# A change to a kernel

A Trainium2 kernel in raw Bass. Each change is traced through the code before it is run; then its result is given, and at the end why.

## The inputs

From the reference program:

~~~python
D_MODEL = 2048
BATCH = 1
SEQ = 256
DEPTH = 1
MEM_LEN = 256
A_HEADS = 6
A_HEAD_DIM = 128
A_KV_RANK = 256
IDX_HEADS = 16
IDX_DIM = 64
TOPK_MAX = 256
Q_BLOCK = 128
B_HEADS = 12
B_KV_HEADS = 2
B_HEAD_DIM = 64
WINDOW = 128
BAND_BLOCK = 128
C_HEADS = 4
C_HEAD_DIM = 128
NUM_BUCKETS = 32
MAX_DISTANCE = 128
EPS = 1e-6
A_WIDTH = A_HEADS * A_HEAD_DIM
B_WIDTH = B_HEADS * B_HEAD_DIM
B_KV_WIDTH = B_KV_HEADS * B_HEAD_DIM
C_WIDTH = C_HEADS * C_HEAD_DIM
N_BRANCH = 3
IN_SIZES = (A_WIDTH, A_KV_RANK, IDX_HEADS * IDX_DIM, IDX_DIM, IDX_HEADS, A_WIDTH,
            B_WIDTH, B_KV_WIDTH, B_KV_WIDTH, B_WIDTH,
            C_WIDTH, C_WIDTH,
            N_BRANCH * D_MODEL)
IN_COLS = sum(IN_SIZES)
N_META = 16
POOL_WIDTH = D_MODEL // 2
POOL_WINDOWS = (2, 4, 8, 16)
N_POOL_GROUPS = len(POOL_WINDOWS)
POOL_GROUP_DIM = POOL_WIDTH // N_POOL_GROUPS
CONV_WIDTH = D_MODEL // 2
CONV_KERNEL = 31
D_FF = 4 * D_MODEL
IN_COLS_2 = POOL_WIDTH + 2 * CONV_WIDTH + 2 * D_MODEL
def setup_inputs(seed=0):
    out = dict(first_inputs(seed))
    for name, value in second_inputs(seed + 1).items():
        if name != "x":
            out[name + "_2"] = value
    return out
def setup_inputs(seed=0):
    import zlib
    import numpy as np
    out = dict(_drawn_inputs(seed))
    spreads = {}
    factors = {'norm_g': 2.907,
     'kv_norm_g': 8.0,
     'idx_k_ln_g': 4.277,
     'idx_k_ln_b': 7.786,
     'q_norm_a': 8.0,
     'k_norm_a': 8.0,
     'q_norm_b': 8.0,
     'k_norm_b': 8.0,
     'sinks_b': 200.0,
     'mem_norm_g': 8.0,
     'q_norm_c': 8.0,
     'k_norm_c': 8.0,
     'gate_bias': 8.0,
     'b_dw_2': 200.0,
     'conv_ln_b_2': 200.0,
     'meta_2': 6.211,
     'g_pre_mix_2': 8.0,
     'pool_scale_2': 8.0,
     'conv_ln_g_2': 64.0,
     'g_post_mix_2': 8.0,
     'g_pre_mlp_2': 8.0,
     'g_post_mlp_2': 8.0}
    for name, (base, spread) in spreads.items():
        noise = np.random.default_rng([zlib.crc32(name.encode()), seed]).standard_normal(out[name].shape)
        drawn = base * np.exp(spread * noise) if base else spread * noise
        out[name] = __import__('jax').numpy.asarray(drawn.astype(out[name].dtype))
    for name, factor in factors.items():
        out[name] = (out[name] * factor).astype(out[name].dtype)
    return out
~~~

## The kernel

This version passes the check below. Parts that the changes do not touch are left out, as marked.

~~~python
import math
from contextlib import ExitStack
import numpy as np
import concourse.bass as bass
from concourse import mybir
F32 = mybir.dt.float32
F32R = mybir.dt.float32r
ALU = mybir.AluOpType
ACT = mybir.ActivationFunctionType
AX = mybir.AxisListType.X
P = 128
D = 2048
KT = D // P
# ... lines 14 to 16 left out
A_HEADS, B_HEADS, C_HEADS = 6, 12, 4
# ... lines 18 to 20 left out
BUCKETS, MAX_DISTANCE = 32, 128
KV_RANK = 256
A_W, B_W, C_W = 768, 768, 512
# ... lines 24 to 28 left out
TAKEN = -3.0e38
GROUP = 256
ROW = 512
SLAB = 4
STAGES = 8
PAIRS = 4
A_CKV, I_Q, I_K = 768, 1024, 2048
A_GATE = 2128
MIX = 5712
# ... lines 38 to 45 stand in the diff
COL, _at = {}, 0
for _name, _n in ROWS0 + ROWS1 + [(n, 1) for n in HALF_ROWS] + [("w_dw_2", DW_ROWS)]:
    COL[_name] = _at
    _at += _n
N0 = sum(n for _, n in ROWS0)
N1 = sum(n for _, n in ROWS1) + len(HALF_ROWS)
PARAM_GROUPS = [(0, N0), (N0, N1), (N0 + N1, DW_ROWS // 2), (N0 + N1 + DW_ROWS // 2, DW_ROWS // 2)]
PARAMS = _at
POOL_ORDER = (3, 2, 1, 0)
POOL_WINDOWS = (2, 4, 8, 16)
KB = 1024
def bucket_starts():
    n = np.arange(T, dtype=np.int32)
    exact = BUCKETS // 2
    nf = np.maximum(n, 1).astype(np.float32)
    large = exact + (np.log(nf / np.float32(exact)) / np.float32(math.log(MAX_DISTANCE / exact))
                     * np.float32(BUCKETS - exact)).astype(np.int32)
    b = np.where(n < exact, n, np.minimum(large, BUCKETS - 1))
    return [int(np.argmax(b == k)) for k in range(BUCKETS)] + [T]
# ... lines 65 to 90 left out
class Part:
    def __init__(self, w, col0, slabs, rhs, ready=None, width=None, cols=GROUP, stride=GROUP, row0=0, rows=None, fine=False):
        self.w, self.col0, self.slabs, self.rhs, self.width, self.cols, self.stride, self.row0 = w, col0, slabs, rhs, width, cols, stride, row0
        self.ready, self.rows, self.by_rows, self.fine = ready, rows, cols == ROW, fine
# ... lines 95 to 109 left out
def build(nc, A, out):
    ctx = ExitStack()
    with ctx:
# ... lines 113 to 124 left out
        params = at("params", 64, [P, PARAMS])
        ident = at("ident", 66, [P, P])
        ones = at("ones", 66.5, [P, P])
# ... lines 128 to 134 left out
        Z = 85
        hT = at("hT", Z, [P, KT, 2, T], F32R)
        late = at("late", Z + 32, [P, 26, T])
        mem_pair = at("mem_pair", Z + 32, [P, KT, 2, T], F32R)
        bkv = at("bkv", Z + 58, [P, 2, 2 * P])
        mem_in = at("mem_in", Z + 64, [P, 2, D])
        x_in = at("x_in", Z + 80, [P, 2, D])
        prow = at("prow", Z + 97, [P, 4, P])
        relb = at("relb", Z + 99, [BUCKETS, A_HEADS + B_HEADS])
        relT = at("relT", Z + 99.5, [A_HEADS + B_HEADS, BUCKETS])
# ... lines 145 to 168 left out
        rs = at("rs", 75.5, [P, 76])
# ... lines 170 to 200 left out
        aux = ctx.enter_context(nc.psum_tensor("aux", [P, 4, 512], F32))
        NB = A_HEADS + B_HEADS
        bias_dram = nc.dram_tensor("bias_rows", [NB, 2 * T], F32, kind="Internal")
# ... lines 204 to 222 left out
        def s(name):
            if name not in S:
                S[name] = sem(name)
            return S[name]
        starts = bucket_starts()
        A = {n: (v[0] if v.shape[0] == 1 else v) for n, v in A.items()}
        def column(name, k=0):
            return params[:, COL[name] + k:COL[name] + k + 1]
        RS = {"x": 0, "mem": 2, "ik": 4, "ck": 6, "aq": 14, "ckv": 26, "ak": 28, "cq": 40, "bq": 48, "bk": 72}
# ... lines 232 to 239 left out
        HEADS = [("A", h) for h in range(A_HEADS)] + [("C", h) for h in range(C_HEADS)] + [("B", h) for h in range(B_HEADS)]
        HEAD_AT = {"late": {17 + 4 * h: h for h in range(6)},
                   "w_up_a": {4 + 4 * h: 6 + h for h in range(8)},
                   "w_up_c": {3 + 4 * h: 14 + h for h in range(8)}}
        META_AT = 4
        UP_B, HEADS_END = 11, 44
        MERGED_AT = {"w_up_b": {UP_B * r + 12: r for r in range(3)}, "w_o": {1: 3}}
        RESIDUAL_AT = {"w_o": {8 * r + 9: r for r in range(3)}, "glu_in": {0: 3}}
        SQUARES_AT = {"w_o": {8 * r + 8: r for r in range(3)}, "glu_in": {0: 3}}
# ... lines 249 to 254 stand in the diff
            return table.get(n - lag)
        def head_cols(kind, t):
            if kind == "C":
                return t * T, (t + 1) * T
            return (0, P) if t == 0 else (P, 3 * P)
        def logits_of(n):
            a, b = (lg, ptb) if HEADS[n][0] == "A" else (lg_bc, ptb_bc)
            width = 4 * P if HEADS[n][0] == "C" else 3 * P
            return a[:, n % 2, 0:width], b[:, n % 2, 0:width], width
# ... lines 264 to 269 left out
        class Tokens:
            def __init__(self, pair, first):
                self.pair, self.first = pair, first
            def __getitem__(self, at):
                _, k, half, cols = at
                return self.pair[:, k, half, self.first + cols.start:self.first + cols.stop]
        def by_rows(w, col0, slabs, lhs, ready=None):
            return Part(w, col0, slabs, None, ready, cols=ROW, stride=ROW, rows=lhs)
        u_rows = Tokens(uT, META)
        jobs = {}
        order = [
            ("mem_kv", Job(2, [by_rows(A["w_mem_kv"], 0, [2] * 8, mem_pair, ("pair_ready", 0))], 2)),
            ("ikw", Job(1, [Part(A["w_in"], I_K, full, rhs_of(hT), ("pair_ready", 8), cols=P)], 2)),
# ... lines 283 to 288 left out
        for w, b, slabs, before in (("w_up_a", 0, 3, 0), ("w_up_c", 2, 2, 3), ("w_up_b", 1, 3, 5)):
# ... lines 290 to 304 left out
        for q in range(4):
            order.append((f"w_up{q}", Job(8, [Part(A["w_up_2"], q * D, full, rhs_of(u2), ("pair_ready", 24), fine=q == 0)], 2)))
            order.append((f"w_down{q}", Job(4, [Part(A["w_down_2"], 0, [2] * 8, None, ("f_ready", 8 * q), cols=ROW, stride=ROW, row0=q * KT, rows=f_pair)], 2, LAST if q == 3 else 0)))
# ... lines 308 to 313 left out
        def load_slab(sp, job, i, u, idx):
# ... lines 315 to 318 left out
            sp.wait_ge(split_done, n + 1)
            sp.sem_inc(issued, 1)
            rows = slice((p.row0 + k) * P, (p.row0 + k + kt) * P)
            src = p.w[rows, bass.ds(p.col0 + step * p.stride, p.cols)] if p.stride else p.w[POOL_ORDER[step], :, :]
            sp.dma_start((stage_rows if p.by_rows else stage)[:, slot, 0:kt, 0:p.cols], src.rearrange("(k p) n -> p k n", p=P)).then_inc(landed[slot], 16)
        def round_high(act, job, i, u, idx):
# ... lines 325 to 330 left out
            act.activation(high[:, pr, 0:kt, 0:p.cols], src[:, slot, 0:kt, 0:p.cols], ACT.Copy).then_inc(high_done, 1)
        def subtract_low(dve, job, i, u, idx):
# ... lines 333 to 337 left out
            dve.tensor_tensor(low[:, pr, 0:kt, 0:p.cols], src[:, slot, 0:kt, 0:p.cols],
                              high[:, pr, 0:kt, 0:p.cols].bitcast(F32), ALU.subtract).then_inc(split_done, 1)
# ... lines 340 to 367 left out
        def by_tile(pe, job, i, u):
            pieces = list(enumerate(job.pieces))[-job.by_tile:]
            for t in range(2):
                for idx, (p, part, k0, kt, _) in pieces:
# ... lines 372 to 379 left out
                    bk = acc[:, 2 * bank + t, 0:p.cols]
                    for k in range(kt):
                        final = k0 + k == sum(p.slabs) - 1
                        high, low = high_rows[:, pr, k, 0:p.cols], low_rows[:, pr, k, 0:p.cols]
# ... lines 384 to 391 left out
        def multiply(pe, job, i, u, beside=None):
            for idx, (p, part, k0, kt, last) in enumerate(job.pieces):
# ... lines 394 to 407 left out
                for k in range(kt if p.rows else 0):
                    first, final = k0 + k == 0, last and k == kt - 1
                    high, low = (v[:, pr, k, 0:p.cols] for v in ((high_rows, low_rows) if p.by_rows else (w_high, w_low)))
                    for t in range(2):
                        bk = acc[:, 2 * bank + t, 0:p.cols]
# ... lines 413 to 416 left out
                for ks, j in [(range(a, min(a + (2 if halved else kt), kt)), j) for a in range(0, kt, 2 if halved else kt)
                              for j in range(0 if p.rows else p.cols // P)]:
# ... lines 419 to 453 left out
        def _(sp):
# ... lines 455 to 457 left out
            def load_rows(group, members, name_of_sem):
                at_row = 0
                for name, n in members:
                    sp.dma_start(prow[at_row:at_row + n, group, :], rows(name)).then_inc(s(name_of_sem), 16)
                    at_row += n
                return at_row
            def other_params():
                at_row = load_rows(1, ROWS1, "params_in")
                for name in HALF_ROWS:
                    for half in range(2):
                        sp.dma_start(prow[at_row:at_row + 1, 1, half * 64:half * 64 + 64], A[name].rearrange("(a n) -> a n", a=1)).then_inc(s("params_in"), 16)
                    at_row += 1
                taps = A["w_dw_2"].rearrange("t (c n) -> (t c) n", n=P)
                for half in range(2):
# ... lines 472 to 492 stand in the diff
            for e in range(8):
                t, r = e // 4, e % 4
                sp.wait_ge(s("rows_ready"), e + 1)
                sp.dma_start(out[0, t * P:(t + 1) * P, r * ROW:(r + 1) * ROW], y_rows[:, t, r * ROW:(r + 1) * ROW]).then_inc(s("stored"), 16)
            sp.wait_ge(s("stored"), 16 * 8)
        @block.gpsimd
        def _(pool):
            link = Chain(pool, pool_link)
            link(pool.memset(ones[:], 1.0))
            link(pool.memset(ident[:], 0.0))
            link(pool.affine_select(out=ident[:], in_=ident[:], compare_op=ALU.not_equal, fill=1.0, base=0,
# ... lines 504 to 508 left out
            pool.sem_inc(s("consts"), 1)
# ... lines 510 to 513 left out
            pool.dma_start(toep[:], bass.AP(bias_dram, 0, [[1, P], [2 * T, NB], [1, T]])).then_inc(s("toep_in"), 16)
# ... lines 515 to 519 left out
            pool.wait_ge(s("flip_copied"), NB // 2)
            pool.affine_select(out=toep[:], in_=toep[:], compare_op=ALU.is_ge, fill=NEG, base=P,
                               pattern=[[0, NB], [-1, T]], channel_multiplier=1).then_inc(s("toep_masked"), 1)
            pool.wait_ge(s("toep_masked"), 1)
            tb = toep[:, A_HEADS:NB, :]
# ... lines 525 to 543 left out
            def load_bias(n):
# ... lines 545 to 549 left out
                cols = slice(branch * D + r * ROW, branch * D + (r + 1) * ROW)
                pool.dma_start(bias_ring[:, n % 2, :], A["gate_bias"][cols].partition_broadcast(P)).then_inc(s(f"bias_in{n % 2}"), 16)
# ... lines 552 to 584 left out
            pool.dma_start(gain_rows[:], A["g_post_mlp_2"].partition_broadcast(P)).then_inc(s("gain_in"), 16)
            pool.wait_ge(s("gain_in"), 16)
            for e in range(6):
                r, t = e // 2, e % 2
                v = y_rows[:, t, r * ROW:(r + 1) * ROW]
                pool.wait_ge(s("row_squared"), e + 1)
                pool.tensor_tensor(v, v, gain_rows[:, r * ROW:(r + 1) * ROW], ALU.mult).then_inc(s("y_scaled"), 1)
        @block.scalar
        def _(act):
# ... lines 594 to 602 stand in the diff
                act.activation(r, r, ACT.Sqrt).then_inc(s("chain_root"), 1)
            def chain_root(c):
                a, b = CHAINS[c]
                act.wait_ge(s("chain_var"), c + 1)
                act.activation(rs[:, a:b], rs[:, a:b], ACT.Sqrt).then_inc(s("chain_root"), 1)
            def high_unit(pair, gain, q, first):
                act.wait_ge(s("turned_pe"), first + q + 1)
                for a in range(2):
                    k = 2 * q + a
# ... lines 612 to 621 stand in the diff
                act.wait_ge(acc_free, 2 + group)
                for t in range(2):
                    act.activation(dst[:, t, :], banks[:, t, :], ACT.Copy, scale=rs_col("mem", t)).then_inc(s("mem_rows"), 1)
# ... lines 625 to 646 stand in the diff
                        high_unit(hT, "norm_g", q, 8)
                if n == 13:
                    chain_root(1)
                if n == 14:
                    mem_evacuate(0, mk_rows)
                if n == 15:
                    mem_evacuate(1, mv_rows)
            rounding("mem_kv", beside=beside_mem)
            rounding("ikw")
            def square_steps(name, n):
# ... lines 657 to 692 left out
            def head_steps(name, n):
# ... lines 694 to 701 left out
                if h is not None:
# ... lines 703 to 706 left out
                    for t in range(2):
                        lo, hi = head_cols(kind, t)
                        if kind == "C":
                            act.activation(l[:, lo:hi], aux[:, 0, lo:hi], ACT.Exp, bias=negmax[:, b, t:t + 1], scale=rs_col("cq", t * C_HEADS + c),
                                           accum_out=denom[:, b, t:t + 1]).then_inc(s("exps"), 1)
                            continue
                        act.activation(l[:, lo:hi], l[:, lo:hi], ACT.Exp, bias=negmax[:, b, t:t + 1],
# ... lines 714 to 720 left out
            def beside_early(n):
# ... lines 722 to 735 left out
                if n == 17:
                    for a in range(2):
                        act.activation(ckv_pair[:, a, 0, :], early[:, E_CKV + a, :], ACT.Copy, scale=column("kv_norm_g", a)).then_inc(s("ckv_high"), 1)
# ... lines 739 to 741 left out
            def kv_body(i, u, part):
# ... lines 743 to 748 left out
                for t in range(2):
                    act.activation(kv_rows[:, t, r * ROW:(r + 1) * ROW], banks[:, t, :], ACT.Copy, scale=rs_col("ckv", t)).then_inc(s("kv_rows"), 1)
# ... lines 751 to 764 left out
            def beside_late(name):
                def steps(n):
# ... lines 767 to 773 left out
                    if 0 <= n - FLIP_AT < NB // 2:
# ... lines 775 to 865 left out
            def residual_high(name, n):
                r = RESIDUAL_AT[name].get(n)
                if r is not None:
                    for q in (2 * r, 2 * r + 1):
                        high_scaled(uT, q, 2 + q % 2, META, "g_pre_mix_2", "h1_turned", "u_high")
# ... lines 871 to 875 left out
            def beside_values(n):
                residual_squares("glu_in", n)
                residual_high("glu_in", n)
                if n == 1:
                    act.wait_ge(s("chain_var"), 7)
                    act.activation(rs_1, rs_1, ACT.Sqrt).then_inc(s("chain_root"), 1)
# ... lines 882 to 896 left out
            def layer_norm_steps(n):
# ... lines 898 to 908 left out
                if 0 <= q < 4:
                    act.wait_ge(s("conv_scaled"), q + 1)
                    for k in (2 * q, 2 * q + 1):
                        act.activation(square[:, q % 2, (k % 2) * T:(k % 2 + 1) * T], conv[:, k, :], ACT.Sigmoid,
                                       bias=column("conv_ln_b_2", k), scale=column("conv_ln_g_2", k)).then_inc(s("conv_sig"), 1)
                        act.wait_ge(s("conv_sig"), k + 1)
                        act.activation(conv[:, k, :], conv[:, k, :], ACT.Identity,
                                       bias=column("conv_ln_b_2", k), scale=column("conv_ln_g_2", k)).then_inc(s("conv_affine"), 1)
# ... lines 917 to 926 left out
            def gate_b_body(i, u, part):
                r = 4 * i + u
                banks, group = group_done(act, jobs["conv_gates"], i, u, part)
                if part == 1:
                    for a in range(2):
                        k = 2 * POOL_ORDER[r] + a
                        act.activation(y_pair[:, k, 0, :], banks[:, a, 0:T], ACT.Copy, scale=column("pool_scale_2", k)).then_inc(s("y_high"), 1)
# ... lines 934 to 967 left out
            def last_mixed(n):
# ... lines 969 to 978 left out
                act.activation(rs_2[:, t:t + 1], rs_2[:, t:t + 1], ACT.Sqrt).then_inc(s("chain_root"), 1)
            def beside_wo_2(n):
                mix_high("w_o_2", n)
                if n == 20:
                    act.activation(warm, ones[:, 0:1], ACT.Sqrt)
            stream(act, round_high, "w_o_2", mixed_body, beside=beside_wo_2, lead=last_mixed)
            for q in range(8):
                high_scaled(u2, q, q % 4, 0, "g_pre_mlp_2", "h2_turned", "u2_high")
# ... lines 987 to 993 left out
            def last_down(i, u, part):
                r = 2 * i + u
                for t in range(2):
# ... lines 997 to 1002 left out
                    if r == 3:
                        act.wait_ge(s("chain_var"), 11 + t)
                        act.activation(out_rs[:, t:t + 1], out_rs[:, t:t + 1], ACT.Sqrt).then_inc(s("chain_root"), 1)
# ... lines 1006 to 1009 left out
        def _(pe):
            def products(name, beside=None):
                job = jobs[name]
                if beside:
                    for step in range(job.steps):
                        multiply(pe, job, step // job.unroll, step % job.unroll, beside)
                    return
                repeat(pe, job.steps, job.unroll, lambda i, u: multiply(pe, job, i, u))
# ... lines 1018 to 1024 stand in the diff
                for a in range(2):
                    k = 2 * q + a
# ... lines 1027 to 1043 stand in the diff
                        pe.transpose(aux[:, 0, q * P:q * P + w], prow[0:w, 1 + q, :], ident[0:w, 0:w])
                    pe.transpose(aux[0:NB, 0, 3 * P:3 * P + BUCKETS], relb[:], ident[0:BUCKETS, 0:BUCKETS]).then_inc(s("params_turned"), 1)
                if 8 <= n < 12:
                    if n == 8:
                        pe.wait_ge(s("x_scaled"), 2)
                        pe.wait_ge(s("params_copied"), 5)
                    for q in (2 * (n - 8), 2 * (n - 8) + 1):
                        turn_unit(x_in, q, 8)
            products("mem_kv", beside_mem)
            products("ikw")
            def sum_steps(name, n):
                i = stages(SQUARE_AT[name], n, 1)
                if i is None:
                    return
                kind, r = SQUARED[i]
                pe.wait_ge(s("squared"), i + 1)
                if i == 1:
                    pe.wait_ge(s("ik_ready"), 1)
                if i == 5:
                    pe.wait_ge(s("chain_done"), 4)
                base = SUMS[kind]
                for t in range(2):
                    for a in range(1 if kind == "ik" else 2):
                        v = square[:, i % 2, a * T + t * P:a * T + (t + 1) * P]
                        if kind == "ik":
                            mm = pe.matmul(aux[:, 1, base + t:base + t + 1], v[0:IDX_DIM, :], ones[0:IDX_DIM, 0:1], start=True, stop=True)
                        elif kind == "ckv":
                            mm = pe.matmul(aux[:, 1, base + t:base + t + 1], v, ones[:, 0:1], start=(a == 0), stop=(a == 1))
# ... lines 1072 to 1074 left out
                        else:
                            c = base + t * (A_HEADS if kind == "aq" else C_HEADS) + 2 * r + a
                            mm = pe.matmul(aux[:, 1, c:c + 1], v, ones[:, 0:1], start=True, stop=True)
                mm.then_inc(s("summed"), 1)
            def turn_keys(rows, bank, p, done):
                for a in range(2):
                    h = 2 * p + a
                    for t in range(2):
                        mm = pe.transpose(aux[:, bank, (2 * a + t) * P:(2 * a + t + 1) * P], rows[:, t, h * P:(h + 1) * P], ident[:])
# ... lines 1084 to 1095 left out
            def beside_early(n):
                if n == 0:
# ... lines 1098 to 1100 left out
                    for t in range(2):
                        mm = pe.transpose(aux[:, 2, t * P:(t + 1) * P], ikw[:, t * P:(t + 1) * P], ident[:])
                    mm.then_inc(s("iw_turned"), 1)
                sum_steps("early", n)
                if n == 4:
                    pe.wait_ge(s("ik_diag"), 2)
                    for t in range(2):
                        mm = pe.matmul(aux[:, 1, t * P:(t + 1) * P], ones[:], k_diag[:, t, :], start=True, stop=True)
# ... lines 1109 to 1117 left out
            def head_logits(h):
# ... lines 1119 to 1135 left out
                for t in range(2):
                    lo, hi = head_cols(kind, t)
                    mm = pe.matmul(aux[:, 0, lo:hi], q[:, t * P:(t + 1) * P], k[:, 0:hi - lo], start=True, stop=True)
                mm.then_inc(s("qk"), 1)
            def turn_probs(h):
# ... lines 1141 to 1144 left out
                for c in range(w // P):
                    mm = pe.transpose(aux[:, 2, c * P:(c + 1) * P], l[:, c * P:(c + 1) * P], ident[:])
                mm.then_inc(s("probs_turned"), 1)
            def weigh_values(h):
# ... lines 1149 to 1154 left out
                if kind == "A":
                    v, lo, hi = kv_rows, A_W + c * P, A_W + (c + 1) * P
                elif kind == "C":
                    v, lo, hi = mv_rows, c * P, (c + 1) * P
                else:
                    v, lo, r = bkv, P + c // (B_HEADS // 2) * 64, (c % 2) * 64
                    hi = lo + 64
                    dst = aux[r:r + 64, 3, 0:T]
                if kind == "C":
                    for t in range(2):
                        for st in range(2):
                            at = (2 * t + st) * P
                            mm = pe.matmul(dst[:, t * P:(t + 1) * P], v[:, st, lo:hi], p[:, at:at + P], start=(st == 0), stop=(st == 1))
                else:
                    pe.matmul(dst[:, 0:P], v[:, 0, lo:hi], p[:, 0:P], start=True, stop=True)
                    pe.matmul(dst[:, P:T], v[:, 0, lo:hi], p[:, P:2 * P], start=True, stop=False)
                    mm = pe.matmul(dst[:, P:T], v[:, 1, lo:hi], p[:, 2 * P:3 * P], start=False, stop=True)
# ... lines 1172 to 1177 left out
            def beside_late(name):
                def steps(n):
# ... lines 1180 to 1182 left out
                    if 0 <= n - FLIP_AT < NB // 2:
# ... lines 1184 to 1191 left out
                    if n == 16:
                        pe.wait_ge(s("flip_copied"), NB // 2)
# ... lines 1194 to 1201 left out
                    if n == 54:
                        pe.wait_ge(s("bk_scaled"), 1)
                        pe.wait_ge(s("logits"), A_HEADS)
                        for t in range(2):
                            mm = pe.transpose(aux[:, 0, t * P:(t + 1) * P], bkv[:, t, 0:P], ident[:])
# ... lines 1207 to 1215 left out
            def turn_rows(rows, q, bank, done):
                for a in range(2):
                    k = 2 * q + a
                    for t in range(2):
                        mm = pe.transpose(aux[:, bank, (2 * a + t) * P:(2 * a + t + 1) * P], rows[:, t, k * P:(k + 1) * P], ident[:])
# ... lines 1221 to 1241 left out
            def beside_wo(n):
                merged_turn("w_o", n)
                if n == META_AT:
                    pe.wait_ge(s("meta_in"), 16)
                    pe.wait_ge(s("merged_ready"), 8)
                    for k in range(KT):
                        mm = pe.transpose(aux[:, 0, k * META:(k + 1) * META], meta_in[:, k * P:(k + 1) * P], ident[0:META, 0:META])
                    mm.then_inc(s("meta_turned"), 1)
                residual_turn("w_o", n)
            def beside_values(n):
                residual_turn("glu_in", n)
                if n == 2:
                    pe.wait_ge(s("diag"), 3)
                    pe.matmul(aux[:, 1, 0:META], ones[0:META, :], meta_diag[:], start=True, stop=True)
                    for t in range(2):
                        mm = pe.matmul(aux[:, 1, META + t * P:META + (t + 1) * P], ones[:], diag[:, t, :], start=True, stop=True)
# ... lines 1258 to 1264 left out
            def layer_norm_sums(n):
                if n == LN_SLAB:
                    pe.wait_ge(s("conv_done"), 1)
                    for k in range(8):
                        mm = pe.matmul(aux[:, 1, 0:T], ones[:], conv[:, k, :], start=(k == 0), stop=(k == 7))
                    mm.then_inc(s("conv_sum"), 1)
                r = n - LN_SLAB - 3
                if 0 <= r < 4:
                    pe.wait_ge(s("conv_sq"), r + 1)
                    for a in range(2):
                        mm = pe.matmul(aux[:, 0, 0:T], ones[:], square[:, r % 2, a * T:(a + 1) * T], start=(r == 0 and a == 0), stop=(r == 3 and a == 1))
# ... lines 1276 to 1288 left out
            def turn_tile(q, t):
                for a in range(2):
                    k = 2 * q + a
                    mm = pe.transpose(aux[:, q % 4, (2 * a + t) * P:(2 * a + t + 1) * P], h_rows[:, t, k * P:(k + 1) * P], ident[:])
# ... lines 1293 to 1302 left out
            for q in range(4):
                pe.wait_ge(s("h2_rows"), 4 + q // 2 + 1)
                turn_tile(q, 1).then_inc(s("h2_turned"), 1)
            for q in range(4):
                products(f"w_up{q}", (lambda n: turn_h2(2 + n) if n < 2 else None) if q == 0 else None)
                products(f"w_down{q}", (lambda n: None) if q == 3 else None)
        @block.vector
        def _(dve):
            link = Chain(dve, dve_link)
# ... lines 1312 to 1318 stand in the diff
                for q, (c0, n) in enumerate(PARAM_GROUPS[1:]):
                    dve.tensor_copy(params[:, c0:c0 + n], aux[:, 0, q * P:q * P + n]).then_inc(s("params_copied"), 1)
                dve.tensor_copy(relT[:], aux[0:NB, 0, 3 * P:3 * P + BUCKETS]).then_inc(s("params_copied"), 1)
                dve.wait_ge(s("params_copied"), 5)
            def bias_rows(eighth):
                dve.wait_ge(s("consts"), 1)
                for b in range(eighth * BUCKETS // 8, (eighth + 1) * BUCKETS // 8):
                    lo = T - starts[b + 1]
                    hi = T - starts[b] if b else 2 * T
                    mm = dve.tensor_scalar(brow[:, lo:hi], zrow[:, lo:hi], relT[:, b:b + 1], None, ALU.add)
                if eighth < 7:
                    return
                mm.then_inc(s("bias_rows"), 1)
            def variance_of(r, src, inv_d, eps):
                dve.tensor_scalar(r, src, inv_d, eps, ALU.mult, ALU.add).then_inc(s("chain_var"), 1)
                dve.wait_ge(s("chain_root"), 8)
                link(dve.reciprocal(r, r))
            def chain_var(c, *parts):
                for kind, first, src, inv_d, eps in parts:
                    n = src.shape[-1]
                    link.put(dve.tensor_scalar(rs[:, RS[kind] + first:RS[kind] + first + n], src, inv_d, eps, ALU.mult, ALU.add))
                dve.wait_ge(dve_link, link.n)
                dve.sem_inc(s("chain_var"), 1)
            def chain_inverse(c):
                a, b = CHAINS[c]
                dve.wait_ge(s("chain_root"), c + 1)
                link(dve.reciprocal(rs[:, a:b], rs[:, a:b]))
# ... lines 1346 to 1348 left out
            def sums(kind, n):
                return aux[:, 1, SUMS[kind]:SUMS[kind] + n]
            def low_unit(pair, gain, q, first):
                dve.wait_ge(s("pair_high"), 2 * (first + q) + 2)
                for a in range(2):
                    k = 2 * q + a
                    link.put(dve.scalar_tensor_tensor(out=pair[:, k, 1, :], in0=aux[:, q % 4, a * T:(a + 1) * T], scalar=column(gain, k),
                                                      in1=pair[:, k, 0, :].bitcast(F32), op0=ALU.mult, op1=ALU.subtract))
# ... lines 1357 to 1364 stand in the diff
                job = jobs[name]
                def body(i, u, part):
                    banks, group = group_done(dve, job, i, u)
                    g = i * job.unroll + u
                    dve.wait_ge(acc_free, 2 + group)
# ... lines 1370 to 1393 stand in the diff
                    chain_var(1, ("mem", 0, own("mem", 2), 1.0 / D, EPS))
                if n == 13:
                    chain_inverse(1)
            splitting("mem_kv", None, beside=beside_mem)
            def ikw_body(i, u, part):
                banks, group = group_done(dve, jobs["ikw"], i, u)
                dve.wait_ge(acc_free, 2 + group)
                dve.tensor_reduce(ikw[:], banks[:, 0, :].rearrange("p (h t) -> p t h", h=2), AX, ALU.add).then_inc(acc_free, 1)
            splitting("ikw", ikw_body)
            def scale_heads(rows, width, kind, t, h, total):
                v = rows[:, t, h * width:(h + 1) * width]
                link.put(dve.tensor_scalar(v, v, rs_col(kind, t * total + h), None, ALU.mult))
            def index_steps(name, n):
# ... lines 1407 to 1409 left out
                for h in () if first is None else (first, first + 1):
# ... lines 1411 to 1413 left out
                    for t in range(2):
                        lo, hi = head_cols("A", t)
                        dve.scalar_tensor_tensor(out=score[:, lo:hi], in0=lg[:, h % 2, lo:hi], scalar=iw[:, t, h:h + 1], in1=score[:, lo:hi],
# ... lines 1417 to 1420 left out
            def topk_steps(n):
# ... lines 1422 to 1426 left out
                for t in range(2):
                    lo, hi = head_cols("A", t)
                    src = score if r == 0 else work
                    link(dve.max(top8[:, t, :], src[:, lo:hi]))
                    link(dve.match_replace(work[:, lo:hi], top8[:, t, :], src[:, lo:hi], TAKEN))
                if r == TOPK // 8 - 1:
                    dve.tensor_scalar(work[:], work[:], TAKEN / 2, NEG, ALU.is_gt, ALU.mult).then_inc(s("topk"), 1)
            def head_logits(h):
# ... lines 1435 to 1442 left out
                for t in range(2):
                    lo, hi = head_cols(kind, t)
                    if kind == "A":
                        link.put(dve.scalar_tensor_tensor(out=l[:, lo:hi], in0=aux[:, 0, lo:hi], scalar=rs_col("aq", t * A_HEADS + c),
                                                          in1=bias_mask[b][:, lo:hi], op0=ALU.mult, op1=ALU.add))
                    elif kind == "B":
                        link.put(dve.scalar_tensor_tensor(out=l[:, lo:hi], in0=aux[:, 0, lo:hi], scalar=rs_col("bq", t * B_HEADS + c),
                                                          in1=toep[:, A_HEADS + c, T - (hi - lo):T], op0=ALU.mult, op1=ALU.add))
                if kind != "C":
                    dve.wait_ge(dve_link, link.n)
                for t in range(2):
                    lo, hi = head_cols(kind, t)
                    src = aux[:, 0, lo:hi] if kind == "C" else l[:, lo:hi]
# ... lines 1456 to 1461 left out
                elif kind == "C":
                    by_token = rs[:, RS["cq"] + c:RS["cq"] + c + C_HEADS + 1:C_HEADS]
# ... lines 1464 to 1467 left out
            def scale_probs(h):
# ... lines 1469 to 1476 left out
                for t in range(2):
                    lo, hi = head_cols(kind, t)
                    link(dve.tensor_scalar(l[:, lo:hi], l[:, lo:hi], denom[:, b, t:t + 1], None, ALU.mult))
# ... lines 1480 to 1501 left out
            def beside_early(n):
# ... lines 1503 to 1514 left out
                if n == 3:
                    chain_inverse(2)
                    for t in range(2):
                        dve.tensor_scalar(k_diag[:, t, :], ident[:], rs_col("ik", t), None, ALU.mult).then_inc(s("ik_diag"), 1)
# ... lines 1519 to 1530 left out
                if n == 18:
                    dve.wait_ge(s("ckv_high"), 2)
                    for a in range(2):
                        link.put(dve.scalar_tensor_tensor(out=ckv_pair[:, a, 1, :], in0=early[:, E_CKV + a, :], scalar=column("kv_norm_g", a),
# ... lines 1535 to 1594 left out
            def gated_product(name, n0, beside):
                job = jobs[name]
                def body(i, u, part):
# ... lines 1598 to 1600 left out
                    cols = slice(r * ROW, (r + 1) * ROW)
# ... lines 1602 to 1611 left out
                    for t in range(2):
                        if n0 == 0:
                            dve.tensor_tensor(merged[:, t, cols], banks[:, t, :], gate[:, t, 0:ROW], ALU.mult).then_inc(s("gate_used"), 1)
# ... lines 1615 to 1622 left out
                    for t in range(2):
                        dve.tensor_tensor(merged[:, t, cols], merged[:, t, cols], gate[:, t, 0:ROW], ALU.add).then_inc(s("gate_used"), 1)
# ... lines 1625 to 1644 left out
            def wo_body(i, u, part):
                banks, _ = group_done(dve, jobs["w_o"], i, u)
                r = 2 * i + u
                cols = slice(r * ROW, (r + 1) * ROW)
                if r == 0:
                    dve.wait_ge(s("x_back"), 16)
                for t in range(2):
                    dve.tensor_tensor(h_rows[:, t, cols], banks[:, t, :], x_rows[:, t, cols], ALU.add).then_inc(s("h1_rows"), 1)
                dve.wait_ge(s("h1_rows"), 2 * r + 2)
                dve.sem_inc(acc_free, 1)
            def residual_low(name, n):
                r = RESIDUAL_AT[name].get(n if name == "glu_in" else n - 1)
                if r is not None:
                    for q in (2 * r, 2 * r + 1):
                        low_scaled(uT, q, 2 + q % 2, META, "g_pre_mix_2", "u_high", 16)
            def beside_wo(n):
                merged_low("w_o", n)
                if n == META_AT + 1:
                    dve.wait_ge(s("meta_turned"), 1)
                    dve.wait_ge(s("meta_squared"), 4)
                    g0 = COL["g_pre_mix_2"]
                    v = tmp[:, 0, 0:KT * META].rearrange("p (k t) -> p k t", k=KT)
                    link(dve.tensor_tensor(v, aux[:, 0, 0:KT * META].rearrange("p (k t) -> p k t", k=KT),
                                           params[:, g0:g0 + KT].unsqueeze(2).to_broadcast([P, KT, META]), ALU.mult))
# ... lines 1669 to 1672 left out
            def beside_values(n):
# ... lines 1674 to 1679 left out
                if n == 1:
# ... lines 1681 to 1683 left out
                    for t in range(2):
                        dve.tensor_scalar(diag[:, t, :], ident[:], rs_1[:, t:t + 1], None, ALU.mult).then_inc(s("diag"), 1)
                    dve.tensor_scalar(meta_diag[:], ident[0:META, 0:META], rs_1[0:META, 2:3], None, ALU.mult).then_inc(s("diag"), 1)
# ... lines 1687 to 1712 left out
            def conv_taps(count):
                for _ in range(count):
# ... lines 1715 to 1720 left out
                    if tap == 0:
                        if n % 2 == 0:
                            dve.wait_ge(s("glu_done"), pair + 1)
                        ins = dve.tensor_scalar(conv[:, k, :], glu[:, k, 0:T], w, column("b_dw_2", k), ALU.mult, ALU.add)
# ... lines 1725 to 1752 left out
            def grp_body(i, u, part):
# ... lines 1754 to 1758 left out
                for a in range(2):
                    k = 2 * POOL_ORDER[r] + a
                    link.put(dve.scalar_tensor_tensor(out=y_pair[:, k, 1, :], in0=banks[:, a, 0:T], scalar=column("pool_scale_2", k),
# ... lines 1762 to 1818 left out
            def conv_out_body(i, u, part):
                r = 4 * i + u
                banks, _ = group_done(dve, jobs["conv_out"], i, u)
                cols = slice(r * ROW, (r + 1) * ROW)
                dve.wait_ge(s("gate_b_sig"), 2 * r + 2)
                for t in range(2):
                    link.put(dve.tensor_tensor(gate_b[:, t, cols], banks[:, t, :], gate_b[:, t, cols], ALU.mult))
                dve.wait_ge(dve_link, link.n)
                dve.sem_inc(acc_free, 1)
                for t in range(2):
                    dve.tensor_tensor(m[:, t, cols], m[:, t, cols], gate_b[:, t, cols], ALU.add).then_inc(s("m_rows"), 1)
# ... lines 1830 to 1837 left out
            def gained(banks, r, t):
                cols = slice(r * ROW, (r + 1) * ROW)
                link.put(dve.tensor_tensor(mixed[:, t, cols], banks[:, t, :], mix_gain[:, cols], ALU.mult))
# ... lines 1841 to 1880 left out
            def low_h2(q):
                low_scaled(u2, q, q % 4, 0, "g_pre_mlp_2", "u2_high", 24)
# ... lines 1883 to 1896 left out
            def up_body(q):
                job = jobs[f"w_up{q}"]
                def body(i, u, part):
# ... lines 1900 to 1906 left out
                    hi, lo = f_pair[:, bass.ds(g * 2, 2), 0, :], f_pair[:, bass.ds(g * 2, 2), 1, :]
                    link(dve.tensor_copy(hi, v))
                    dve.tensor_tensor(lo, v, hi.bitcast(F32), ALU.subtract).then_inc(s("f_ready"), 1)
# ... lines 1910 to 1927 left out
            def last_down():
# ... lines 1929 to 1933 left out
                cols = slice(3 * ROW, 4 * ROW)
                for t in range(2):
# ... lines 1936 to 1939 left out
                    v = y_rows[:, t, cols]
                    dve.tensor_tensor(v, acc[:, 2 * bank + t, :], v, ALU.add).then_inc(s("down"), 1)
                    dve.wait_ge(s("down"), 24 + 7 + t)
                    link.put(dve.tensor_tensor(tmp[:, t, 0:ROW], v, gain_rows[:, cols], ALU.mult))
# ... lines 1944 to 1961 left out
_NAMES = ["x", "mem", "norm_g", "w_in", "kv_norm_g", "w_kv_up", "idx_k_ln_g", "idx_k_ln_b", "q_norm_a", "k_norm_a",
          "q_norm_b", "k_norm_b", "sinks_b", "mem_norm_g", "w_mem_kv", "q_norm_c", "k_norm_c", "w_up_a", "w_up_b",
          "w_up_c", "gate_bias", "w_o", "rel_bias", "meta_2", "g_pre_mix_2", "w_in_2", "w_pool_grp_2", "pool_scale_2",
          "w_pool_out_2", "w_dw_2", "b_dw_2", "conv_ln_g_2", "conv_ln_b_2", "w_conv_out_2", "w_o_2", "g_post_mix_2",
          "g_pre_mlp_2", "w_up_2", "w_down_2", "g_post_mlp_2"]
# ... lines 1967 to 1978 left out
~~~

## The check

Each version is built for the chip and then run in the instruction-level simulator with its race detector on. The run must end, and the outputs must be finite and agree with the reference within bounds. A version can fail by a data race, a semaphore race, a deadlock, NaN or inf, wrong values, a read of memory that it has not written, or a refusal by the build. The simulator fills memory that was never written with NaN and refuses most reads of bytes that still belong to an earlier tile.

## Change 1, to the kernel above

~~~diff
--- before.py
+++ after.py
@@ -38,8 +38,8 @@
 E_AQ, E_CKV, E_IQ = 0, 6, 8
 L_AGATE, L_BQ, L_BGATE, L_CQ, L_CGATE = 0, 6, 12, 18, 22
 B_KV_COL, B_GATE_COL, B_KV = 3664, 3920, 2
-ROWS0 = [("norm_g", 16), ("mem_norm_g", 16), ("g_pre_mix_2", 16), ("g_pre_mlp_2", 16)]
-ROWS1 = [("pool_scale_2", 8), ("b_dw_2", 8), ("conv_ln_g_2", 8), ("conv_ln_b_2", 8), ("kv_norm_g", 2),
+ROWS0 = [("mem_norm_g", 16)]
+ROWS1 = [("norm_g", 16), ("g_pre_mix_2", 16), ("g_pre_mlp_2", 16), ("pool_scale_2", 8), ("b_dw_2", 8), ("conv_ln_g_2", 8), ("conv_ln_b_2", 8), ("kv_norm_g", 2),
          ("q_norm_a", 1), ("k_norm_a", 1), ("q_norm_c", 1), ("k_norm_c", 1)]
 HALF_ROWS = ["q_norm_b", "k_norm_b", "idx_k_ln_g", "idx_k_ln_b"]
 DW_ROWS = TAPS * (CONV_W // P)
@@ -249,6 +249,8 @@
         MIXED_AT = {"conv_out": {4 * r + 5: r for r in range(3)}, "w_o_2": {1: 3}}
         SILU_AT = {48: 0, 50: 1, 52: 2}
         LATE = {"late": 0, "bkv": 24, "late2": 28}
+        def mem_units(n):
+            return (2, 3) if n == 0 else (n + 3,) if n < 5 else ()
         def rs_col(kind, i=0):
             return rs[:, RS[kind] + i:RS[kind] + i + 1]
         def stages(table, n, lag):
@@ -472,21 +474,18 @@
                     sp.dma_start(prow[0:DW_ROWS // 2, 2 + half, :], taps[half * DW_ROWS // 2:(half + 1) * DW_ROWS // 2, :]).then_inc(s("params_in"), 16)
                 sp.dma_start(relb[:], A["rel_bias"]).then_inc(s("params_in"), 16)
                 sp.dma_start(sinks, A["sinks_b"].partition_broadcast(P)).then_inc(s("sinks_in"), 16)
-            load_rows(0, ROWS0, "params0_in")
             x_of_rows = A["x"][0] if A["x"].shape[0] == 1 else A["x"]
             for name in names:
                 job = jobs[name]
                 if name == "mem_kv":
                     xr = x_of_rows
                     for n in range(2 * job.S):
-                        if n == 1:
-                            sp.wait_ge(s("mem_in1"), 16)
                         load_slab(sp, job, 0, n // job.S, n % job.S)
-                        if n == 2:
+                        if n == 4:
                             for c in range(4):
                                 cols = slice(c * 512, (c + 1) * 512)
                                 sp.dma_start(x_in[:, :, cols], xr[:, cols].rearrange("(t p) d -> p t d", p=P)).then_inc(s("x_in"), 16)
-                        if n == 4:
+                        if n == 9:
                             other_params()
                     continue
                 repeat(sp, job.steps, job.unroll, lambda i, u: [load_slab(sp, job, i, u, idx) for idx in range(job.S)])
@@ -594,9 +593,9 @@
             def rounding(name, body=None, beside=None):
                 stream(act, round_high, name, body, beside=beside)
             head_count = [0]
-            for c in range(4):
-                cols = slice(c * 512, (c + 1) * 512)
-                act.dma_start(mem_in[:, :, cols], A["mem"][:, cols].rearrange("(t p) d -> p t d", p=P)).then_inc(s(f"mem_in{c}"), 16)
+            act.dma_start(prow[0:N0, 0, :], A["mem_norm_g"].rearrange("(a n) -> a n", n=P)).then_inc(s("params0_in"), 16)
+            for c, lo, hi in ((0, 0, 256), (0, 256, 512), (1, 512, 1024), (2, 1024, 1536), (3, 1536, 2048)):
+                act.dma_start(mem_in[:, :, lo:hi], A["mem"][:, lo:hi].rearrange("(t p) d -> p t d", p=P)).then_inc(s(f"mem_in{c}"), 16)
             def root():
                 r = rstd[:, 0:T]
                 act.wait_ge(s("chain_var"), 8)
@@ -612,10 +611,14 @@
                     act.activation(pair[:, k, 0, :], aux[:, q % 4, a * T:(a + 1) * T], ACT.Copy, scale=column(gain, k)).then_inc(s("pair_high"), 1)
             def row_squares(src, kind, t, done):
                 act.activation(junk[:], src[:, t, :], ACT.Square, accum_out=sq[:, RS[kind] + t:RS[kind] + t + 1]).then_inc(s(done), 1)
-            act.wait_ge(s("params_copied"), 1)
+            act.wait_ge(s("consts"), 1)
+            act.activation(rs[:, 0:1], ones[:, 0:1], ACT.Sqrt)
             for q in range(4):
-                high_unit(mem_pair, "mem_norm_g", q, 0)
                 round_high(act, jobs["mem_kv"], 0, 0, q)
+                if q == 0:
+                    act.wait_ge(s("params_copied"), 1)
+                if q < 2:
+                    high_unit(mem_pair, "mem_norm_g", q, 0)
             def mem_evacuate(step, dst):
                 banks, group = group_done(act, jobs["mem_kv"], 0, step)
                 act.wait_ge(s("chain_done"), 2)
@@ -625,22 +628,22 @@
                 act.wait_ge(s("mem_rows"), 2 * step + 2)
                 act.sem_inc(acc_free, 1)
             def beside_mem(n):
-                if n < 4:
-                    high_unit(mem_pair, "mem_norm_g", 4 + n, 0)
-                if n in (4, 5):
-                    if n == 4:
+                for q in mem_units(n):
+                    high_unit(mem_pair, "mem_norm_g", q, 0)
+                if n in (3, 4):
+                    if n == 3:
                         act.wait_ge(s("x_in"), 64)
                     else:
                         act.wait_ge(s("input_squared"), 1)
-                    row_squares(x_in, "x", n - 4, "input_squared")
-                if n == 6:
+                    row_squares(x_in, "x", n - 3, "input_squared")
+                if n == 5:
                     chain_root(0)
                 if n in (7, 12):
                     act.wait_ge(s("input_squared"), 2)
                     if n == 12:
                         act.wait_ge(s("input_squared"), 3)
                     for c in range(4):
-                        act.wait_ge(s(f"mem_in{c}"), 16)
+                        act.wait_ge(s(f"mem_in{c}"), 16 if c else 32)
                     row_squares(mem_in, "mem", 0 if n == 7 else 1, "input_squared")
                 if 8 <= n < 12:
                     for q in (2 * (n - 8), 2 * (n - 8) + 1):
@@ -1018,7 +1021,7 @@
             pe.sem_inc(used, PAIRS)
             pe.wait_ge(s("consts"), 1)
             pe.wait_ge(s("params0_in"), 16 * len(ROWS0))
-            pe.transpose(aux[:, 0, 0:N0], prow[0:N0, 0, :], ident[0:N0, 0:N0]).then_inc(s("params_turned"), 1)
+            pe.transpose(aux[:, 3, 0:N0], prow[0:N0, 0, :], ident[0:N0, 0:N0]).then_inc(s("params_turned"), 1)
             def turn_unit(src, q, first):
                 if q >= 4:
                     pe.wait_ge(s("pair_ready"), first + q - 3)
@@ -1027,17 +1030,17 @@
                     for t in range(2):
                         mm = pe.transpose(aux[:, q % 4, (2 * a + t) * P:(2 * a + t + 1) * P], src[:, t, k * P:(k + 1) * P], ident[:])
                 mm.then_inc(s("turned_pe"), 1)
-            pe.wait_ge(s("params_copied"), 1)
-            for q in range(4):
-                if q % 2 == 0:
-                    pe.wait_ge(s(f"mem_in{q // 2}"), 16)
+            for q in range(2):
+                pe.wait_ge(s("mem_in0"), 16 * (q + 1))
                 turn_unit(mem_in, q, 0)
             def beside_mem(n):
-                if n < 4:
-                    if n % 2 == 0:
-                        pe.wait_ge(s(f"mem_in{2 + n // 2}"), 16)
-                    turn_unit(mem_in, 4 + n, 0)
-                if n == 5:
+                for q in mem_units(n):
+                    if q == 3:
+                        pe.wait_ge(s("params_copied"), 1)
+                    if q % 2 == 0:
+                        pe.wait_ge(s(f"mem_in{q // 2}"), 16)
+                    turn_unit(mem_in, q, 0)
+                if n == 6:
                     pe.wait_ge(s("pair_ready"), 8)
                     pe.wait_ge(s("params_in"), 16 * (len(ROWS1) + 2 * len(HALF_ROWS) + 3))
                     for q, (c0, w) in enumerate(PARAM_GROUPS[1:]):
@@ -1312,7 +1315,7 @@
             dve.sem_inc(split_done, STAGES)
             dve.sem_inc(acc_free, 2)
             dve.wait_ge(s("params_turned"), 1)
-            dve.tensor_copy(params[:, 0:N0], aux[:, 0, 0:N0]).then_inc(s("params_copied"), 1)
+            dve.tensor_copy(params[:, 0:N0], aux[:, 3, 0:N0]).then_inc(s("params_copied"), 1)
             dve.wait_ge(s("params_copied"), 1)
             def other_params():
                 dve.wait_ge(s("params_turned"), 2)
@@ -1357,8 +1360,9 @@
                 dve.wait_ge(dve_link, link.n)
                 dve.sem_inc(s("pair_ready"), 1)
             for q in range(4):
-                low_unit(mem_pair, "mem_norm_g", q, 0)
                 subtract_low(dve, jobs["mem_kv"], 0, 0, q)
+                if q < 2:
+                    low_unit(mem_pair, "mem_norm_g", q, 0)
             def splitting(name, body, links=0, beside=None):
                 stream(dve, subtract_low, name, body, link, links, beside)
             def fold_into(name, dst, tile0=0, done=None):
@@ -1370,24 +1374,24 @@
                     fold(dve, dst[:, bass.ds(tile0 + g * 2, 2), :], banks).then_inc(acc_free, 1)
                 return body
             def beside_mem(n):
-                if n < 4:
-                    low_unit(mem_pair, "mem_norm_g", 4 + n, 0)
+                for q in mem_units(n):
+                    low_unit(mem_pair, "mem_norm_g", q, 0)
                 if n == 5:
                     dve.wait_ge(s("input_squared"), 2)
                     chain_var(0, ("x", 0, own("x", 2), 1.0 / D, EPS))
-                if n in (6, 7):
-                    if n == 6:
+                if n in (5, 6):
+                    if n == 5:
                         chain_inverse(0)
-                    dve.tensor_scalar(x_in[:, n - 6, :], x_in[:, n - 6, :], rs_col("x", n - 6), None, ALU.mult).then_inc(s("x_scaled"), 1)
-                if n == 6:
+                    dve.tensor_scalar(x_in[:, n - 5, :], x_in[:, n - 5, :], rs_col("x", n - 5), None, ALU.mult).then_inc(s("x_scaled"), 1)
+                if n == 7:
                     other_params()
                     for i, (a, b) in enumerate((("q_norm_a", "k_norm_a"), ("q_norm_c", "k_norm_c"), ("q_norm_b", "k_norm_b"))):
                         link(dve.tensor_tensor(k_gain[:, i:i + 1], column(a), column(b), ALU.mult))
-                if n == 8:
+                if n == 12:
                     for half in range(2):
                         dve.tensor_scalar(center[:, half * 64:half * 64 + 64], ident[0:64, 0:64], 1.0 / IDX_DIM, None, ALU.subtract).then_inc(s("center"), 1)
-                if 9 <= n < 13:
-                    for q in (2 * (n - 9), 2 * (n - 9) + 1):
+                if 8 <= n < 12:
+                    for q in (2 * (n - 8), 2 * (n - 8) + 1):
                         low_unit(hT, "norm_g", q, 8)
                 if n == 12:
                     dve.wait_ge(s("input_squared"), 4)
~~~

### Trace

1. The hunks in order.
- `ROWS0` shrinks to `mem_norm_g`; `ROWS1` gains `norm_g`, `g_pre_mix_2`, `g_pre_mlp_2`. This alters `COL`, `N0`, `N1`, `PARAM_GROUPS`.
- `mem_units(n)` is new: (2, 3) at n=0, then 4, 5, 6, 7 at n=1 to 4.
- SP drops `load_rows(0, ...)` and the `mem_in1` wait; the `x_in` loads move to n=4, `other_params` to n=9.
- ACT issues the `mem_norm_g` load and five `mem` loads, two of them on `mem_in0`.
- ACT adds a Sqrt into `rs[:, 0:1]`; the prelude does two units and rounds first.
- ACT `beside_mem`: units from `mem_units`, x squares at 3 and 4, root at 5, `mem_in0` total 32.
- PE: parameter transpose goes to `aux` bank 3; prelude of two units waiting `16 * (q + 1)`; second parameter group at n=6.
- DVE: copy from bank 3, prelude of two, x scaling at 5 and 6, `other_params` at 7, `center` at 12, hT low units at 8 to 11.

2. Parameter counts. `N0` = 16. `ROWS1` sums to 48 + 32 + 2 + 4 = 86, and with four half rows `N1` = 90. `prow` has 128 rows per group, so 90 fits. `DW_ROWS` = 31 × 8 = 248, halves of 124. `PARAMS` = 16 + 90 + 248 = 354, the same as 64 + 42 + 248. In bank 0 the pieces start at 0, 128, 256 with widths 90, 124, 124, and `relT` at 384 with 32: inside 512 columns.

3. Parameter semaphores. `params_in` is awaited at 16 × (12 + 8 + 3) = 368; SP issues 12 row loads, 8 half loads, 2 tap loads and `relb`, which is 23. `params0_in` is awaited at 16 and gets one DMA. Both waits need the full total.

4. Is `norm_g` read before it is copied? ACT's first hT `high_unit` waits `turned_pe` ≥ 9, and PE produces that at n=8 after `pe.wait_ge(s("params_copied"), 5)`. DVE copies at n=7 after `params_turned` 2, which PE gives at n=6. The chain holds.

5. Bank 3 of `aux`. PE writes 16 columns there, DVE copies them and raises `params_copied` to 1, and unit 3, the first other user of bank 3, is preceded by `if q == 3: pe.wait_ge(s("params_copied"), 1)`. Units 0 to 2 use banks 0 to 2, and the Trainium skill's PSUM page lists collisions only within one bank and quadrant. Closed.

6. The `mem_in` loads. ACT runs `for c, lo, hi in ((0, 0, 256), (0, 256, 512), ...)`, each `.then_inc(s(f"mem_in{c}"), 16)`. The first two are issued one after the other with no wait between them, so both are in flight and both raise `mem_in0`. PE then runs, for q=0, `pe.wait_ge(s("mem_in0"), 16)` and `turn_unit(mem_in, 0, 0)`, which reads columns 0 to 255 of both token tiles; for q=1 it waits 32.

7. Can 16 be reached while columns 0 to 255 are incomplete? Each DMA counts up in single steps from its participating engines. The Trainium skill's DMA page says that two in-flight DMAs sharing one semaphore let a wait for the first DMA's total pass on the second's early engine completions, with stale partitions observed. It also says completion is not FIFO per issuing engine. For example, 15 steps from the first and 1 from the second make 16 with one engine's share missing. The common ACT queue therefore does not close this. The wait for 16 can be met by either DMA's increments.

8. Does another line order it? PE's earlier waits are `consts` and `params0_in`. The latter covers only the separate `prow` DMA, issued first. No printed wait between that and the q=0 transpose depends on the first mem load. ACT's 32 wait comes later, at n=7. The fault stands. Before the change each `mem_in{c}` had one DMA.

9. Two other waits on shared DMA semaphores. `x_in` is awaited at 64 with four DMAs, and `stored` at 128 with eight. Those are full totals, so they do not repeat the pattern.

10. Unit order and deadlock. For unit 4 at n=1, PE waits `pair_ready` ≥ 1, which DVE gives in its prelude after `subtract_low` of slab 0; that needs ACT's `round_high` of slab 0, which precedes ACT's `params_copied` wait. Unit 7 at n=4 waits `pair_ready` ≥ 4, given by unit 3 at n=0. Slab n needs unit n, and units 2 to 7 come at or before their slabs. The waits run forward.

11. The x chain. ACT squares x at n=3 and 4, DVE `chain_var(0)` at n=5 waits `input_squared` 2, ACT `chain_root(0)` at n=5 follows, and DVE `chain_inverse(0)` waits for it. DVE scales at 5 and 6; PE needs `x_scaled` 2 at n=8. For hT, PE, ACT and DVE all work at n=8, and PE's unit 4 at n=10 waits `pair_ready` 9, which DVE gives at n=8. SP's `x_in` loads follow slab 4, within the eight initial credits of `split_done`; no cycle appears in the printed lines.

12. The added Sqrt writes `rs[:, 0:1]` after `consts`, which follows the write of `ones`. DVE's later write of that column waits `input_squared` 2, raised by later ACT instructions on a FIFO queue. `chain_root(0)` then reads what DVE wrote. Operands are SBUF and legal. The users of `center` are in left-out lines and cannot be traced.

13. Weighing. The layout, PSUM use and unit schedule hold in the printed lines. The fault is the partial wait on `mem_in0` with two unordered DMAs, met at PE's first mem transpose. It exists on every build, since nothing orders the two increments, and a race detector should report it as a wait that different increments can satisfy. The underlying early read of `mem_in` is the same defect seen as a data race. The forecast is a semaphore race.

Verdict before the run: it fails with a semaphore race (chance of passing: 10 in 100).

### Result

The version failed with a semaphore race.

~~~text
SemaphoreRace: PE (I-5851) waits for semaphore $153 mem_in0 >= 16, which can be met by Activation (I-2953) (incremented it to 16) and also by Activation (I-2954) (incremented it to 32): on hardware the wait may pass after either.
~~~

## Trying a fix

Steps 6 to 8 found this fault: the PE wait is unit 0's, and the two Activation increments are the first two loads of `mem`. Each early load needs its own semaphore. Pairing the last two loads on `mem_in3`, awaited in full, needs no fifth one.

~~~diff
--- before.py
+++ after.py
@@ -595,5 +595,5 @@
             head_count = [0]
             act.dma_start(prow[0:N0, 0, :], A["mem_norm_g"].rearrange("(a n) -> a n", n=P)).then_inc(s("params0_in"), 16)
-            for c, lo, hi in ((0, 0, 256), (0, 256, 512), (1, 512, 1024), (2, 1024, 1536), (3, 1536, 2048)):
+            for c, lo, hi in ((0, 0, 256), (1, 256, 512), (2, 512, 1024), (3, 1024, 1536), (3, 1536, 2048)):
                 act.dma_start(mem_in[:, :, lo:hi], A["mem"][:, lo:hi].rearrange("(t p) d -> p t d", p=P)).then_inc(s(f"mem_in{c}"), 16)
             def root():
@@ -644,5 +644,5 @@
                         act.wait_ge(s("input_squared"), 3)
                     for c in range(4):
-                        act.wait_ge(s(f"mem_in{c}"), 16 if c else 32)
+                        act.wait_ge(s(f"mem_in{c}"), 32 if c == 3 else 16)
                     row_squares(mem_in, "mem", 0 if n == 7 else 1, "input_squared")
                 if 8 <= n < 12:
@@ -1032,5 +1032,5 @@
                 mm.then_inc(s("turned_pe"), 1)
             for q in range(2):
-                pe.wait_ge(s("mem_in0"), 16 * (q + 1))
+                pe.wait_ge(s(f"mem_in{q}"), 16)
                 turn_unit(mem_in, q, 0)
             def beside_mem(n):
@@ -1038,6 +1038,6 @@
                     if q == 3:
                         pe.wait_ge(s("params_copied"), 1)
-                    if q % 2 == 0:
-                        pe.wait_ge(s(f"mem_in{q // 2}"), 16)
+                    if q in (2, 4):
+                        pe.wait_ge(s(f"mem_in{q // 2 + 1}"), 8 * q)
                     turn_unit(mem_in, q, 0)
                 if n == 6:
~~~

Units 0, 1 and 2 each wait 16 on a semaphore with one load; unit 4 waits 32 on `mem_in3`, the full total of its two loads, and covers units 5 to 7. ACT's waits use the same totals. Unit 4 now depends on both last loads, which need nothing from PE, so no cycle arises. A second fault hidden behind this one, perhaps around `center` or `rs`, is the main risk. Chance of passing: 85 in 100.

The patched version passed the check.

The run confirms that the semaphore race on `mem_in0` is gone and that nothing else fails in the check; the patched version was not run on a chip. The patch cures the fault: each of the first three loads has its own semaphore, and `mem_in3` is awaited only at its full 32. It keeps all five loads and both early units. Unit 4 now also waits for the load of columns 1536 to 2047, which it does not read.

## Why change 1 failed

The rule that decides the case concerns a wait for at least a count. An increment that the wait did not count is safe if it is ordered after the wait, or after the increments that were counted; a DMA's increment races when it is ordered after neither. The message states that race. Before the change, one load per semaphore left no uncounted increment.

A chip would be exposed too: the DMA page reports stale partitions from this sharing on trn2. For this kernel that is not run.

The trace in hindsight. The forecast was right. Steps 6 to 8 decided it, and they hold. Steps 10 and 11 leaned on left-out lines of `multiply` and `stream`; step 12 says so for `center`. The pass of the patched version bears these steps out, since it left the unit schedule and the place of `center` as the change set them.

To carry over. When a change adds an increment to a semaphore, as by splitting one DMA into two, check every wait below the new total: a DMA's increment that the wait does not count must be ordered after the wait or after the counted ones. With two DMAs in flight, an intermediate count does not say which bytes have landed.
